# A change to a kernel

A Trainium2 kernel in Tile. Each change is traced through the code before it is run; then its result is given, and at the end why.

## The inputs

From the reference program:

~~~python
D_MODEL = 1024
BATCH = 1
SEQ = 1024
DEPTH = 1
HEAD_DIM = 64
BLOCK = 128
A_Q_HEADS = 16
A_KV_HEADS = 2
A_GROUP = A_Q_HEADS // A_KV_HEADS
A_WINDOW = 128
B_PATTERNS = ((128, 1), (512, 4), (2048, 16))
B_HEADS_PER_GROUP = 8
B_HEADS = B_HEADS_PER_GROUP * len(B_PATTERNS)
A_Q_W = A_Q_HEADS * HEAD_DIM
A_KV_W = A_KV_HEADS * HEAD_DIM
B_W = B_HEADS * HEAD_DIM
B_OUT_W = B_HEADS_PER_GROUP * HEAD_DIM
IN_W = A_Q_W + 2 * A_KV_W + 3 * B_W + 2 * D_MODEL
D_FF = -(-8 * D_MODEL // (3 * 256)) * 256
ROPE_THETA = 10000.0
LN_EPS = 1e-5
DEEPNORM_ALPHA = (2 * DEPTH) ** 0.25
DEEPNORM_BETA = (8 * DEPTH) ** -0.25
NEG_INF = -1e30
kernel_name = "hybrid_swa_sink_dilated_gated_deepnorm_adaln"
_drawn_inputs = setup_inputs
def setup_inputs(seed: int = 0) -> dict:
    key = jax.random.key(seed)
    ks = jax.random.split(key, 20)
    f32 = jnp.float32
    nrm = lambda k, shape, scale: jax.random.normal(k, shape, f32) * scale
    x = jax.random.normal(ks[0], (BATCH, SEQ, D_MODEL), f32)
    c = jax.random.normal(ks[1], (BATCH, D_MODEL), f32)
    offset = jax.random.randint(ks[2], (BATCH, 1), 0, 1024, dtype=jnp.int32)
    positions = offset + jnp.arange(SEQ, dtype=jnp.int32)[None, :]
    return {
        "x": x,
        "c": c,
        "positions": positions,
        "w_ada": nrm(ks[3], (DEPTH, D_MODEL, 6 * D_MODEL), 0.1 * D_MODEL ** -0.5),
        "b_ada": nrm(ks[4], (DEPTH, 6 * D_MODEL), 0.01),
        "w_in": nrm(ks[5], (DEPTH, D_MODEL, IN_W), D_MODEL ** -0.5),
        "sinks": nrm(ks[6], (DEPTH, A_Q_HEADS), 1.0),
        "w_branch_a": nrm(ks[7], (DEPTH, A_Q_W, D_MODEL), A_Q_W ** -0.5),
        "w_branch_b": nrm(ks[8], (DEPTH, B_OUT_W, D_MODEL), B_OUT_W ** -0.5),
        "w_o": nrm(ks[9], (DEPTH, D_MODEL, D_MODEL), DEEPNORM_BETA * D_MODEL ** -0.5),
        "ln1_g": 1.0 + nrm(ks[10], (DEPTH, D_MODEL), 0.02),
        "ln1_b": nrm(ks[11], (DEPTH, D_MODEL), 0.02),
        "w_gate_up": nrm(ks[12], (DEPTH, D_MODEL, 2 * D_FF), D_MODEL ** -0.5),
        "w_down": nrm(ks[13], (DEPTH, D_FF, D_MODEL), DEEPNORM_BETA * D_FF ** -0.5),
        "ln2_g": 1.0 + nrm(ks[14], (DEPTH, D_MODEL), 0.02),
        "ln2_b": nrm(ks[15], (DEPTH, D_MODEL), 0.02),
    }
def setup_inputs(seed=0):
    import zlib
    import numpy as np
    out = dict(_drawn_inputs(seed))
    spreads = {}
    factors = {'b_ada': 7.675,
     'sinks': 8.0,
     'ln1_g': 2.804,
     'ln1_b': 2.72,
     'ln2_g': 2.873,
     'ln2_b': 2.865}
    for name, (base, spread) in spreads.items():
        noise = np.random.default_rng([zlib.crc32(name.encode()), seed]).standard_normal(out[name].shape)
        drawn = base * np.exp(spread * noise) if base else spread * noise
        out[name] = __import__('jax').numpy.asarray(drawn.astype(out[name].dtype))
    for name, factor in factors.items():
        out[name] = (out[name] * factor).astype(out[name].dtype)
    return out
~~~

## The kernel

This version passes the check below. Parts that the changes do not touch are left out, as marked.

~~~python
import math
from contextlib import ExitStack
import numpy as np
import concourse.bass as bass
import concourse.tile as tile
from concourse import mybir
from concourse._compat import with_exitstack
F32 = mybir.dt.float32
F32R = mybir.dt.float32r
I32 = mybir.dt.int32
AF = mybir.ActivationFunctionType
OP = mybir.AluOpType
PSUM = bass.MemoryType.PSUM
DRAM = bass.MemoryType.DRAM
P = 128
T = 1024
D = 1024
KC = D // P
HD = 64
NB = T // P
TH = T // 2
A_PAIRS = 8
B_PAIRS = 4
B_DIL = (1, 4, 16)
D_FF = 2816
NF = D_FF // P
ALPHA = 2.0 ** 0.25
EPS = 1e-5
NEG = -1e30
QS = HD ** -0.5
TWO_PI = (6.28125, 0.0019350051879882812, 3.0199159819567866e-07)
PI_F = 3.1415925
ROUND = 12582912.0
SWAP16 = [(i + 16) % 32 for i in range(32)]
class Weights:
    def __init__(self, nc, pool, raw_bufs=3):
        self.nc, self.pool, self.ahead = nc, pool, raw_bufs
        self.jobs, self.raws, self.done, self.sent, self.used = [], {}, [], 0, 0
        self.limit = None
    def add(self, src, kh, scale=None, dest=None):
        self.jobs.append((src, kh, scale, dest))
    def send(self):
        while self.sent < min(len(self.jobs), len(self.done) + self.ahead):
            raw = self.pool.tile([P, 512], F32, name="w_raw", tag="w_raw", bufs=self.ahead)
            self.nc.sync.dma_start(raw, self.jobs[self.sent][0])
            self.raws[self.sent] = raw
            self.sent += 1
    def step(self):
        i = len(self.done)
        if i >= (len(self.jobs) if self.limit is None else self.limit):
            return
        self.send()
        _, kh, scale, dest = self.jobs[i]
        raw = self.raws.pop(i)
        if scale is not None:
            self.nc.gpsimd.tensor_tensor(raw, raw, scale(), op=OP.mult)
        if dest is None:
            hi, lo = [self.pool.tile([P, 512], F32R, name=s, tag=s, bufs=4) for s in ("w_hi", "w_lo")]
        else:
            hi, lo = dest()
        self.nc.scalar.activation(hi, raw, AF.Copy)
        self.nc.vector.tensor_tensor(lo, raw, hi, op=OP.subtract)
        self.done.append((hi, lo, kh))
        self.send()
    def prepare(self, pieces):
        while len(self.done) < min(self.used + pieces, len(self.jobs)):
            self.step()
    def take(self, pieces):
        self.prepare(pieces)
        got = self.done[self.used:self.used + pieces]
        self.used += pieces
        kh = got[0][2]
        n = 512 // kh
        return lambda k: [got[k // kh][s][:, (k % kh) * n:(k % kh + 1) * n] for s in range(2)]
@with_exitstack
def decoder_layer(ctx: ExitStack, tc: tile.TileContext, I, out, dbg=None):
    nc = tc.nc
    dbg = dbg or {}
    const = ctx.enter_context(tc.tile_pool(name="const", bufs=1))
    wpool = ctx.enter_context(tc.tile_pool(name="wpool", bufs=2))
    bigu = ctx.enter_context(tc.tile_pool(name="bigu", bufs=8))
    dram = ctx.enter_context(tc.tile_pool(name="dram", bufs=1, space=DRAM))
    ctx.enter_context(tc.manual_schedule())
    c_raw = const.tile([P, KC], F32, name="c_raw")
    nc.sync.dma_start(c_raw, I["c"])
    b_pp = const.tile([P, 48], F32, name="b_pp")
    ident = const.tile([P, P], F32, name="ident")
    ones = const.tile([P, P], F32, name="ones")
    nc.vector.memset(ones, 1.0)
    def split(hi, lo, src):
        nc.scalar.activation(hi, src, AF.Copy)
        nc.vector.tensor_tensor(lo, src, hi, op=OP.subtract)
    c_act = const.tile([P, KC], F32, name="c_act")
    nc.scalar.activation(c_act, c_raw, AF.Exp, scale=-1.0)
# ... lines 95 to 97 left out
    def wide(name, pool, halves=(0, 1)):
        ts = {(s, t, k): pool.tile([P, 4, TH], F32R, name=f"{name}{s}{t}{k}", tag="big")
              for t in halves for k in range(2) for s in range(2)}
        return lambda s, t, k: ts[s, t, k // 4][:, k % 4]
    u = wide("u", bigu)
    gates = {}
    def mac(ps, w, m, first, last):
        nc.tensor.matmul(ps, w[0], m[0], start=first, stop=False)
        nc.tensor.matmul(ps, w[0], m[1], start=False, stop=False)
        nc.tensor.matmul(ps, w[1], m[0], start=False, stop=last)
    ws = Weights(nc, wpool)
    EARLY = 3
    def add_chunk(src, pieces, kh, scale=None, dest=None):
        for i in range(pieces):
            ws.add(src[:, i * 512:(i + 1) * 512], kh, scale, dest)
# ... lines 113 to 134 left out
    late, wd_t, pools = {}, {}, {"bigu": bigu}
    def pair_dest(store, key, pool, name):
        def dest():
            if key not in store:
                store[key] = [pools[pool(key)].tile([P, 2, D], F32R, name=name, tag="big"), 0]
            hl, c = store[key]
            store[key][1] += 1
            return hl[:, 0, c * 512:(c + 1) * 512], hl[:, 1, c * 512:(c + 1) * 512]
        return dest
    for eh in range(2):
# ... lines 145 to 147 left out
    ws.limit = len(ws.jobs)
# ... lines 149 to 155 left out
    tab = ph1.enter_context(tc.tile_pool(name="tab", bufs=1, side="right"))
    ps_pj = ph1.enter_context(tc.tile_pool(name="ps_pj", bufs=2, space=PSUM))
    ps_s = ph1.enter_context(tc.tile_pool(name="ps_s", bufs=2, space=PSUM))
    ps_t = ph1.enter_context(tc.tile_pool(name="ps_t", bufs=2, space=PSUM))
    ps_o = ph1.enter_context(tc.tile_pool(name="ps_o", bufs=2, space=PSUM))
    cos_t = tab.tile([P, T], F32, name="cos_t")
    sin_t = tab.tile([P, T], F32, name="sin_t")
    mask = tab.tile([P, 3, P], F32, name="mask")
    mask_c = tab.tile([P, P], F32, name="mask_c")
    sinks = tab.tile([P, 16], F32, name="sinks")
    freq = tab.tile([P, 3], F32, name="freq")
    oa_d = dram.tile([A_PAIRS, P, T], F32, name="oa_d")
    ob_d = dram.tile([B_PAIRS, P, T], F32, name="ob_d")
    ga_d = dram.tile([KC, P, T], F32, name="ga_d")
    st_d = dram.tile([B_PAIRS, 3, 2, 2, T], F32, name="st_d")
    wt_d = dram.tile([B_PAIRS, 3, 2, T], F32, name="wt_d")
    wa_d = dram.tile([A_PAIRS, 2, T], F32, name="wa_d")
    h_d = dram.tile([NF, P, T], F32, name="h_d")
    early = {}
    with tc.tile_pool(name="pro", bufs=2) as pro:
        wa_t, xt_t, raw_t, early_w, acc_t = {}, {}, {}, {}, {}
        on_pe = (4, 0, 0, 1, 1, 1, 1, 1)
        def fetch(j):
            wa_t[j] = pro.tile([P, KC, 2 * P], F32, name="wa", bufs=3)
            for k in (0, 4):
                nc.sync.dma_start(wa_t[j][:, k:k + 4].rearrange("p a b -> p (a b)"),
                                  I["w_ada_m"][j][:, k * 2 * P:(k + 4) * 2 * P])
            xt_t[j] = pro.tile([P, T], F32, name="xt", bufs=3)
            nc.sync.dma_start(xt_t[j], I["xT"][j])
            if j < EARLY:
                raw_t[j] = pro.tile([P, T], F32, name="e_raw", bufs=2)
                nc.sync.dma_start(raw_t[j], I["w_in"][j])
        ps_m = ps_t.tile([P, TH], F32, name="pt")
        def ada_sum(j):
            acc_t[j] = pro.tile([P, 2 * P], F32, name="acc", bufs=2)
            k0 = on_pe[j]
            nc.vector.tensor_scalar(acc_t[j], wa_t[j][:, k0], c_act[:, k0:k0 + 1], None, op0=OP.mult)
            for k in range(k0 + 1, KC):
                nc.vector.scalar_tensor_tensor(acc_t[j], wa_t[j][:, k], c_act[:, k:k + 1], acc_t[j],
                                               op0=OP.mult, op1=OP.add)
        def ada_direct(j):
            for s in range(2):
                for k in range(on_pe[j]):
                    nc.tensor.matmul(ps_m[:, 2 * j + s:2 * j + s + 1], wa_t[j][:, k, s * P:(s + 1) * P],
                                     c_act[:, k:k + 1], start=(j == 0 and s == 0 and k == 0), stop=False,
                                     skip_group_check=True)
        def ada_rest(j):
            for s in range(2):
                nc.tensor.matmul(ps_m[:, 2 * j + s:2 * j + s + 1], acc_t[j][:, s * P:(s + 1) * P], ones[:, :1],
                                 start=False, stop=(s == 1), skip_group_check=True)
        def modulate(j):
            mod = pro.tile([P, 2], F32, name="mod", bufs=3)
            nc.vector.tensor_tensor(mod, ps_m[:, 2 * j:2 * j + 2], b_pp[:, j:j + 9:8], op=OP.add)
            nc.vector.tensor_scalar(mod[:, 1:2], mod[:, 1:2], 1.0, None, op0=OP.add)
            ut = pro.tile([P, T], F32, name="ut", bufs=2)
# ... lines 211 to 218 left out
        def first_macs(j):
            todo = [(e, k) for e in range(min(j + 1, EARLY)) for k in ([j] if j > e else range(j + 1))]
            def high(e, k):
                for t in range(2):
                    for i, w in enumerate(early_w[e][k]):
                        nc.tensor.matmul(early[e][t], w, u(0, t, k), start=(k == 0 and i == 0), stop=False,
                                         skip_group_check=True)
            def low(e, k):
                for t in range(2):
                    nc.tensor.matmul(early[e][t], early_w[e][k][0], u(1, t, k), start=False, stop=(k == KC - 1),
                                     skip_group_check=True)
# ... lines 230 to 233 left out
        def table_steps():
            ang = pro.tile([P, T], F32, name="ang", bufs=1)
            pb = [ps_s.tile([P, TH], F32, name="s") for _ in range(2)]
# ... lines 237 to 242 left out
            turn = pro.tile([P, T], F32, name="turn", bufs=1)
# ... lines 244 to 257 left out
        pos_i = pro.tile([1, T], I32, name="pos_i", bufs=1)
# ... lines 259 to 262 left out
        pos_f = pro.tile([1, T], F32, name="pos_f", bufs=1)
# ... lines 264 to 268 left out
        for j in range(KC):
# ... lines 270 to 288 left out
            if j < EARLY:
                hl = [pro.tile([P, T], F32R, name=s, bufs=EARLY) for s in ("e_hi", "e_lo")]
# ... lines 291 to 293 left out
                early[j] = [pool.tile([P, TH], F32, name=("pj", "s", "po")[j]) for _ in range(2)]
# ... lines 295 to 299 left out
        for _ in tables:
            pass
    att = ph1.enter_context(tc.tile_pool(name="att", bufs=2, side="right", reuse_waits="tile"))
    mask_a, mask_b = mask[:, 0:3:2], mask[:, 1:3]
    later = []
    def soon(n, fn):
        later.append([n, fn])
    def tick():
        for x in later:
            x[0] -= 1
        for x in [x for x in later if x[0] <= 0]:
            later.remove(x)
            x[1]()
    def flush():
        while later:
            tick()
    def gemm_u(ps, w, steps=(1, 5)):
        n = 0
        for t in range(2):
            for k in range(KC):
                mac(ps[t], w(k), (u(0, t, k), u(1, t, k)), k == 0, k == KC - 1)
                if k % 2:
                    if n in steps:
                        ws.step()
                    n += 1
                    yield t if k == KC - 1 else None
    def project(e, evacuate):
        if e in early:
            ps = early.pop(e)
            for t in range(2):
                evacuate(t, ps[t])
            return
        w = ws.take(2)
        ps = [ps_pj.tile([P, TH], F32, name="pj") for _ in range(2)]
        for t in gemm_u(ps, w):
            if t is not None:
                evacuate(t, ps[t])
            yield
    def by_residue(ap, r):
        return ap.rearrange("p (j r) -> p r j", r=r)
    def residue_half(ap, r, t):
        jn = TH // r
        return ap.rearrange("p (r j) -> p r j", r=r)[:, :, t * jn:(t + 1) * jn]
    def rotary(e, r, then):
        res = att.tile([P, T], F32, name="o", bufs=4) if e == 2 else att.tile([P, T], F32, name="r", bufs=1)
        def evacuate(t, ps):
            a = att.tile([P, TH], F32, name="ra", bufs=2)
            b = att.tile([P, TH], F32, name="rb", bufs=2)
            s = slice(t * TH, (t + 1) * TH)
            nc.vector.tensor_tensor(a, ps, cos_t[:, s], op=OP.mult)
            nc.vector.stream_shuffle(b, ps, SWAP16)
            eng = nc.vector if t and e < EARLY else nc.gpsimd
            eng.tensor_tensor(b, b, sin_t[:, s], op=OP.mult)
            eng.tensor_tensor(residue_half(res, r, t), by_residue(a, r), by_residue(b, r), op=OP.add)
            if t:
                then(res)
        return project(e, evacuate)
    LO, HI = slice(0, 64), slice(64, 128)
    def q_stacks(e, r, box):
        def stack(res, h):
            own, other = ((LO, HI), (HI, LO))[h]
            q = att.tile([P, T], F32R, name="qs", bufs=4)
            nc.scalar.activation(q[own], res[own], AF.Copy)
            nc.vector.tensor_tensor(q[other], res[own], q[own], op=OP.subtract)
            box.setdefault("q", []).append(q)
        def then(res):
            for h in range(2):
                soon(2 + h + (4 if e < EARLY else 0), lambda h=h: stack(res, h))
        return rotary(e, r, then)
    def k_stacks(e, r, both, box):
        def stack(res, h):
            own, other = ((LO, HI), (HI, LO))[h]
            kh = att.tile([P, T], F32R, name="kh", bufs=4)
# ... lines 373 to 376 left out
            if both or not los:
                los.append(att.tile([P, T], F32R, name="kl", bufs=2))
# ... lines 379 to 383 left out
        def then(res):
            for h in range(2):
                soon(2 + h + (2 if e < EARLY else 0), lambda h=h: stack(res, h))
        return rotary(e, r, then)
    def values(e, r, box):
        vt = att.tile([P, T], F32, name="vt", bufs=1)
        box["v"] = v = att.tile([P, NB, P], F32, name="v", bufs=2)
        def turn(h):
            pt = ps_t.tile([P, 4, P], F32, name="pt")
            for i in range(4):
                nc.tensor.transpose(pt[:, i, :], vt[:, (4 * h + i) * P:(4 * h + i + 1) * P], ident)
            nc.vector.tensor_copy(v[:, 4 * h:4 * h + 4, :], pt)
        def evacuate(t, ps):
            nc.scalar.activation(residue_half(vt, r, t), by_residue(ps, r), AF.Copy)
            if t:
                soon(2, lambda: turn(0))
                soon(3, lambda: turn(1))
        return project(e, evacuate)
    def scores(un, qr):
        box, prev, st = un["box"], un["prev"], un["st"]
        probs = att.tile([P, 2, 2, 2, P], F32, name="probs", bufs=2)
        un["probs", qr] = probs
        khs, kls = (box["kh"], box["kl"]) if "kv" not in un else ([kv_a["kh"][un["kv"]]] * 2, [kv_a["kl"][un["kv"]]] * 2)
        pss = [ps_s.tile([P, 2, 2, P], F32, name="s") for _ in range(2)]
# ... lines 408 to 418 left out
        mx = att.tile([P, 2, 2], F32, name="mx", bufs=3)
# ... lines 420 to 429 left out
    def exponentials(un, qr):
        prev, st, probs = un["prev"], un["st"], un["probs", qr]
        for h in range(2):
            for i in range(2):
                b = 2 * qr + i
                pr = probs[:, h, i, 0 if prev(b) else 1:]
                nc.scalar.activation(pr, pr, AF.Exp, bias=st[:, 0, h, b:b + 1], accum_out=st[:, 1, h, b:b + 1])
    def slots_of(un, b0, b1):
        slots = []
        for b in range(b0, b1):
            if un["prev"](b):
                slots.append((b, b - 1))
            slots.append((b, b))
        return slots
    def turn_probs(un, qr):
        probs, half = un.pop(("probs", qr)), qr // 2
        if qr % 2 == 0:
            un["pts", half] = att.tile([P, 2, 8, P], F32, name="ptsb", bufs=2)
# ... lines 448 to 450 left out
        for h in range(2):
            if not (h and together):
                pt = ps_t.tile([P, 4, P], F32, name="pt")
# ... lines 454 to 460 left out
    def weigh(un, half):
        slots = slots_of(un, 4 * half, 4 * half + 4)
        jobs, i = [], 0
# ... lines 464 to 468 left out
        po = ps_o.tile([P, TH], F32, name="po")
        pts = un.pop(("pts", half))
        if half == 0:
            un["o"] = att.tile([P, T], F32, name="o", bufs=4)
# ... lines 473 to 479 left out
    def tok(ap, r):
        return ap.rearrange("p (r j) -> p j r", r=r)
    def nat(ap, r):
        return ap.rearrange("p (j r) -> p j r", r=r)
    def send_stats(un):
        p, g = un["b"]
        pt = ps_t.tile([P, 4, P], F32, name="pt")
        nc.tensor.transpose(pt[:32, 0, :], un["st"].rearrange("p a h b -> p (a h b)"), ident)
        sr = att.tile([32, P], F32, name="sr", bufs=2)
        nc.vector.tensor_copy(sr, pt[:32, 0, :])
        nc.sync.dma_start(st_d[p, g].rearrange("a h (b q) -> (a h b) q", q=P), sr)
    outs, sums = {}, {}
    def keep_sums(un):
        p, st = un["a"], un["st"]
        es = att.tile([P, 2, NB], F32, name="es", bufs=2)
        for h in range(2):
            nc.scalar.activation(es[:, h], st[:, 0, h], AF.Exp, bias=un["sink"](h))
        nc.vector.tensor_tensor(es, es, st[:, 1], op=OP.add)
        nc.vector.reciprocal(es, es)
        sums["es", p] = es
    def send_sums(p):
        es = sums.pop(("es", p))
        pt = ps_t.tile([P, 4, P], F32, name="pt")
        nc.tensor.transpose(pt[:16, 0, :], es.rearrange("p h b -> p (h b)"), ident)
        sr = att.tile([32, P], F32, name="sr", bufs=2)
        nc.vector.tensor_copy(sr[:16], pt[:16, 0, :])
        side(p)[0].dma_start(wa_d[p].rearrange("h (b q) -> (h b) q", q=P), sr[:16])
    def fetch_bcast(key, src):
        wb = att.tile([P, T], F32, name="wb", bufs=1) if key != A_PAIRS - 1 else att.tile([P, T], F32, name="vt", bufs=1)
        for h in range(2):
            side(key)[0].dma_start(wb[h * 64:(h + 1) * 64], src[h:h + 1].to_broadcast([64, T]))
        sums[key] = wb
    def side(p):
        return (nc.gpsimd, nc.gpsimd) if p == A_PAIRS - 1 else (nc.sync, nc.vector)
    def scale_a(p):
        o = outs.pop(p)
        side(p)[1].tensor_tensor(o, o, sums.pop(p), op=OP.mult)
        side(p)[0].dma_start(oa_d[p], o)
        if "oa" in dbg:
            nc.sync.dma_start(dbg["oa"][p], o)
    def combine_load(p):
        buf = att.tile([P, T], F32, name="cst", bufs=1)
        sums[p] = buf
        st = buf[:16, :6 * P].rearrange("p (g s q) -> p g s q", g=3, s=2)
        for g, r in enumerate(B_DIL):
            for s in range(2):
                for h in range(2):
                    src = st_d[p, g, s, h].rearrange("(r b j) -> b r j", r=r, b=NB)
                    nc.sync.dma_start(st[h * 8:(h + 1) * 8, g, s].rearrange("p (r j) -> p r j", r=r), src)
# ... lines 529 to 546 left out
    def combine_apply(p, g):
        og, o0, r = outs[p, g], outs[p, 0], B_DIL[g]
        nc.vector.tensor_tensor(og, og, sums.pop((p, g)), op=OP.mult)
        if g:
            nc.vector.tensor_tensor(nat(o0, r), nat(o0, r), tok(og, r), op=OP.add)
        if g == 2:
            nc.sync.dma_start(ob_d[p], o0)
            if "ob" in dbg:
                nc.sync.dma_start(dbg["ob"][p], o0)
# ... lines 556 to 565 left out
    def sigmoid_half(dst, ps):
        nc.scalar.activation(dst, ps, AF.Tanh, scale=0.5)
        nc.vector.tensor_scalar(dst, dst, 0.5, 0.5, op0=OP.mult, op1=OP.add)
    def stream():
# ... lines 570 to 581 left out
        for dc in tail_gates:
            g = att.tile([P, T], F32, name="r", bufs=1)
# ... lines 584 to 589 left out
    def pump(upto):
        while progress[0] < min(upto, total):
            next(flow)
            progress[0] += 1
            tick()
    def unit(n):
        return units[n] if 0 <= n < len(units) else {}
# ... lines 597 to 617 left out
    LEAD = 6
    subs = [(un, qr) for un in units for qr in range(4)]
    pump(ends[0] + LEAD + 2)
    for s in range(len(subs) + 2):
# ... lines 622 to 624 left out
        at = lambda x: pump(min(int(start + (stop - start) * (i + x) / 4), total - 1))
        if s < len(subs):
            un, qr = subs[s]
            if qr == 0:
                un["st"] = att.tile([P, 2, 2, NB], F32, name="st", bufs=3)
# ... lines 630 to 647 left out
    for _ in flow:
# ... lines 649 to 657 left out
    zp = ctx.enter_context(tc.tile_pool(name="zp", bufs=2, side="right", reuse_waits="tile"))
    misc = ctx.enter_context(tc.tile_pool(name="misc", bufs=1, side="right", reuse_waits="tile"))
    pools["low"] = low = ctx.enter_context(tc.tile_pool(name="low", bufs=6, reuse_waits="tile"))
    ph2b = ExitStack()
    mix = ph2b.enter_context(tc.tile_pool(name="mix", bufs=2, reuse_waits="tile"))
    ps2x = ExitStack()
    ps_2 = ps2x.enter_context(tc.tile_pool(name="ps_2", bufs=8, space=PSUM, reuse_waits="tile"))
    merged = [zp.tile([P, 4, T], F32, name="zt", tag="zt") for _ in range(2)]
    def mrg(dc, t):
        return merged[dc // 4][:, dc % 4, t * TH:(t + 1) * TH]
    o_src = [oa_d[p] for p in range(A_PAIRS)] + [ob_d[p] for p in range(B_PAIRS)]
    o_raws, o_sent = [], [0]
    def send_parts(upto):
        while o_sent[0] < min(upto, len(o_src)) and len(o_raws) < 2:
            raw = mix.tile([P, T], F32, name="o_raw", bufs=2)
            nc.sync.dma_start(raw, o_src[o_sent[0]])
            o_raws.append(raw)
            o_sent[0] += 1
    def o_parts(b):
        parts = []
        for k in range(4):
            send_parts(4 * b + 4)
            hl = low.tile([P, 2, T], F32R, name="o_hl", tag="big")
            split(hl[:, 0], hl[:, 1], o_raws.pop(0))
            parts.append(hl)
        return parts
    shsc = misc.tile([P, 2, KC], F32, name="shsc")
    def ada_steps():
        for m in (2, 3, 4, 5):
            acc = mix.tile([P, T], F32, name="acc", bufs=1)
            raws = {}
            for k in range(KC + 1):
                if k < KC:
                    raws[k] = mix.tile([P, T], F32, name="a_raw", bufs=2)
# ... lines 692 to 698 left out
            if m in (2, 5):
                gt = (mix if m == 2 else misc).tile([P, T], F32, name=f"gate{m}", bufs=1)
                nc.sync.dma_start(gt, I["b_ada"][:, m * D:(m + 1) * D].to_broadcast([P, D]))
                for t in range(2):
                    s = slice(t * TH, (t + 1) * TH)
                    ps = ps_2.tile([P, TH], F32, name="p2")
# ... lines 705 to 708 left out
            else:
                ps = ps_2.tile([P, TH], F32, name="p2")
# ... lines 711 to 717 left out
    def make_gate(i, *steps):
        g = mix.tile([P, T], F32, name="gt", bufs=2)
        gts[i] = g
        if i in made_early:
            nc.sync.dma_start(g, ga_d[i - 8])
            return
        ps = [ps_2.tile([P, TH], F32, name="p2") for _ in range(2)]
        for n, t in enumerate(gemm_u(ps, ws.take(2), *steps)):
            if n % 4 == 2:
                next(ada, None)
            if t is not None:
                sigmoid_half(g[:, t * TH:(t + 1) * TH], ps[t])
    def merge(b, dc, t, ps, g):
        m = mrg(dc, t)
        if b == 0:
            nc.scalar.activation(m, ps, AF.Copy)
        elif b == 1:
            nc.vector.tensor_tensor(m, m, ps, op=OP.add)
            nc.gpsimd.tensor_tensor(m, m, g[:, t * TH:(t + 1) * TH], op=OP.mult)
        else:
            tmp = mix.tile([P, TH], F32, name="gy", tag="half", bufs=4)
            nc.vector.tensor_tensor(tmp, ps, g[:, t * TH:(t + 1) * TH], op=OP.mult)
            nc.gpsimd.tensor_tensor(m, m, tmp, op=OP.add)
    mg = None
    send_parts(2)
    def split_merged(dcs):
        for dc in dcs:
            for t in range(2):
                split(mg(0, t, dc), mg(1, t, dc), mrg(dc, t))
                if "mg" in dbg:
                    nc.sync.dma_start(dbg["mg"][dc * P:(dc + 1) * P, t * TH:(t + 1) * TH], mrg(dc, t))
    for kind, i in order:
# ... lines 750 to 762 left out
        ps = [ps_2.tile([P, TH], F32, name="p2") for _ in range(2)]
        for n, (t, k) in enumerate([(t, k) for t in range(2) for k in range(4)] if dc not in (0, KC - 1) else
# ... lines 765 to 767 left out
            if n == 3:
                ws.step()
        if dc == 3:
            send_parts(len(o_src))
        for t in range(2):
            merge(b, dc, t, ps[t], gts.get(i))
# ... lines 774 to 777 left out
    for _ in ada:
        pass
    def norm_params(n):
        gb = misc.tile([P, 2, D], F32, name="gb", tag="gb")
        for i, s in enumerate("gb"):
            nc.sync.dma_start(gb[:, i], I[f"ln{n}_{s}"].to_broadcast([P, D]))
        return gb
    bst = {}
    def half_stats(tb, eh):
        if eh == 0:
            bst[tb] = misc.tile([P, 2, 6], F32, name="bst", bufs=3)
        nc.vector.bn_stats(bst[tb][:, eh], zrow(tb)[:, eh * 512:(eh + 1) * 512])
    def moments(tb):
        mv = misc.tile([P, 2], F32, name="bmv", bufs=3)
        nc.vector.bn_aggr(mv, bst.pop(tb))
        rs = misc.tile([P, 2], F32, name="brs", bufs=3)
        nc.vector.tensor_scalar(rs[:, 0:1], mv[:, 1:2], EPS, None, op0=OP.add)
        nc.scalar.activation(rs[:, 0:1], rs[:, 0:1], AF.Sqrt)
        return mv, rs
    def norm_quick(tb, gb, dst=None):
        z = zrow(tb)
        mv, rs = moments(tb)
        nc.vector.scalar_tensor_tensor(z, z, mv[:, 0:1], gb[:, 0], op0=OP.subtract, op1=OP.mult)
        nc.vector.reciprocal(rs[:, 0:1], rs[:, 0:1])
        for c in ((slice(0, D),) if dst is None else (slice(0, 512), slice(512, D))):
            nc.vector.scalar_tensor_tensor(z[:, c], z[:, c], rs[:, 0:1], gb[:, 1, c], op0=OP.mult, op1=OP.add)
            if dst is not None:
                nc.sync.dma_start(dst[tb * P:(tb + 1) * P, c], z[:, c])
    def norm_shared(tb, gb, dst):
        z = zrow(tb)
        mv, rs = moments(tb)
        nc.vector.reciprocal(rs[:, 0:1], rs[:, 0:1])
        nc.vector.scalar_tensor_tensor(rs[:, 1:2], mv[:, 0:1], -1.0, rs[:, 0:1], op0=OP.mult, op1=OP.mult)
        nc.scalar.activation(z, z, AF.Identity, bias=rs[:, 1:2], scale=rs[:, 0:1])
        def finish():
            nc.vector.tensor_tensor(z, z, gb[:, 0], op=OP.mult)
            nc.gpsimd.tensor_tensor(z, z, gb[:, 1], op=OP.add)
            nc.sync.dma_start(dst[tb * P:(tb + 1) * P], z)
        return finish
    gb1 = norm_params(1)
    zt = [zp.tile([P, 4, T], F32, name="zt", tag="zt") for _ in range(2)]
    def zrow(tb):
        return zt[tb // 4][:, tb % 4, :]
    def m_blk(k, tb):
        c = slice((tb % 4) * P, (tb % 4 + 1) * P)
        return mg(0, tb // 4, k)[:, c], mg(1, tb // 4, k)[:, c]
    xr_t, XB = {}, (4, 2)
    def fetch_x(tb, eh, pool):
        xr_t[tb, eh] = pool.tile([P, 512], F32, name="xr", tag="half" if eh == 0 else "xr", bufs=XB[eh])
        nc.sync.dma_start(xr_t[tb, eh], I["x"][tb * P:(tb + 1) * P, eh * 512:(eh + 1) * 512])
    def residual(ps, tb, eh):
        nc.vector.scalar_tensor_tensor(zrow(tb)[:, eh * 512:(eh + 1) * 512], xr_t.pop((tb, eh)), ALPHA, ps,
                                       op0=OP.mult, op1=OP.add)
    banks = [ps_2.tile([P, TH], F32, name="p2") for _ in range(NB)]
    for tb in range(XB[0]):
        fetch_x(tb, 0, mix)
    for kp in range(4):
        w = ws.take(2)
        for k2 in range(2):
            k = 2 * kp + k2
            for tb in range(NB):
                mac(banks[tb], m_blk(k, tb), w(k2), k == 0, k == KC - 1)
                if tb == 1 or (tb == 5 and k >= 2):
                    ws.step()
    for tb in range(NB):
        residual(banks[tb], tb, 0)
        if tb + XB[0] < NB:
            fetch_x(tb + XB[0], 0, mix)
    w_late = [ws.take(2) for _ in range(4)]
    ps2x.close()
    ph2b.close()
    gx = ctx.enter_context(tc.tile_pool(name="gx", bufs=2, side="right", reuse_waits="tile"))
    x2_ctx = ExitStack()
    x2p = x2_ctx.enter_context(tc.tile_pool(name="x2p", bufs=1, side="right", reuse_waits="tile"))
    ps_f = ctx.enter_context(tc.tile_pool(name="ps_f", bufs=6, space=PSUM, reuse_waits="tile"))
    ps_x = ctx.enter_context(tc.tile_pool(name="ps_x", bufs=2, space=PSUM, reuse_waits="tile"))
    lnpp = misc.tile([P, 2, KC], F32, name="lnpp")
# ... lines 855 to 857 left out
    def normalize(tb):
        z = zrow(tb)
        mv, rs = moments(tb)
        nc.vector.reciprocal(rs[:, 0:1], rs[:, 0:1])
        nc.vector.scalar_tensor_tensor(rs[:, 1:2], mv[:, 0:1], -1.0, rs[:, 0:1], op0=OP.mult, op1=OP.mult)
        nc.scalar.activation(z, z, AF.Identity, bias=rs[:, 1:2], scale=rs[:, 0:1])
    def gain(tb):
        nc.gpsimd.tensor_tensor(zrow(tb), zrow(tb), gb1[:, 0], op=OP.mult)
        nc.gpsimd.tensor_tensor(zrow(tb), zrow(tb), gb1[:, 1], op=OP.add)
    def turned(dst, t, dc):
        px = ps_x.tile([P, 4, P], F32, name="px")
        for i in range(4):
            nc.tensor.transpose(px[:, i, :], zt[t][:, i, dc * P:(dc + 1) * P], ident)
        nc.scalar.activation(dst, px.rearrange("p a b -> p (a b)"), AF.Identity,
                             bias=lnpp[:, 1, dc:dc + 1], scale=lnpp[:, 0, dc:dc + 1])
    B = {}
    def operand(name, pool):
        B[name] = [pool.tile([P, 4, TH], F32R, name=f"{name}{s}", tag="big") for s in ("h", "l")]
    def split_to(name, k, src, eng=None):
        hi, lo = B[name]
        nc.scalar.activation(hi[:, k], src, AF.Copy)
        (eng or nc.vector).tensor_tensor(lo[:, k], src, hi[:, k], op=OP.subtract)
    raw11 = low.tile([P, 4, TH], F32, name="raw11", tag="big")
    raw21 = x2p.tile([P, 4, TH], F32, name="raw21")
    def early_input(dc):
        name, raw, k = ("b11", raw11, dc) if dc < 4 else ("b21", raw21, dc - 4)
        if name not in B:
            operand(name, bigu)
        turned(raw[:, k], 0, dc)
        split_to(name, k, raw[:, k], nc.gpsimd)
    raws, sums_w, ready = {}, {}, []
    def g_load(p, both=True):
        r1 = gx.tile([P, T], F32, name="r1", bufs=2)
        nc.sync.dma_start(r1, I["w_gate_up"][p])
        r2 = None
        if both:
            r2 = gx.tile([P, T], F32, name="r2", bufs=2)
            nc.sync.dma_start(r2, I["w_gate_up"][NF + p])
        raws[p] = (r1, r2)
    H0, H1 = slice(0, 512), slice(512, 1024)
    def g_sums(p, step):
        r1, r2 = raws[p]
        tt = nc.gpsimd.tensor_tensor
        if step == 0:
            s1 = gx.tile([P, 512], F32, name="s1", bufs=1)
            s2 = gx.tile([P, 512], F32, name="s2", bufs=1)
            sums_w[p] = (s1, s2)
            tt(s1, r2[:, H0], r2[:, H1], op=OP.add)
        elif step == 1:
            tt(sums_w[p][1], sums_w[p][0], r1[:, H0], op=OP.subtract)
        elif step == 2:
            tt(r2[:, H0], r1[:, H0], r2[:, H0], op=OP.subtract)
        else:
            tt(r1[:, H1], r1[:, H1], sums_w[p][1], op=OP.subtract)
    PRODUCTS = ("b11", "b21", "t2", "t1", "t3", "b22", "t4")
    def g_source(p, i):
        r1, r2 = raws[p]
        return (lambda: r1[:, H0], lambda: r1[:, H1], lambda: sums_w[p][1], lambda: sums_w[p][0],
                lambda: r2[:, H0], lambda: r1[:, H1], lambda: r2[:, H1])[i]()
    def g_split(p, i):
        hi, lo = [wpool.tile([P, 512], F32R, name=s, tag=s, bufs=4) for s in ("w_hi", "w_lo")]
        split(hi, lo, g_source(p, i))
        ready.append((hi, lo))
    def product(ps, i, first):
        hi, lo = ready.pop(0)
        b = B[PRODUCTS[i]]
        for k in range(4):
            c = slice(k * P, (k + 1) * P)
            for n, (w, m) in enumerate(((hi, b[0]), (hi, b[1]), (lo, b[0]))):
                nc.tensor.matmul(ps, w[:, c], m[:, k], start=first and k == 0 and n == 0, stop=k == 3 and n == 2,
                                 skip_group_check=True)
    EARLY_PAIRS = 3
    INPUT_AT = {5: (2, 4, 6), 6: (1, 3, 5), 7: (2, 5)}
    input_dc = iter(range(KC))
    fetch_x(0, 1, x2p)
    fetch_x(1, 1, x2p)
    for tb in range(NB):
        half_stats(tb, 0)
        ps = ps_f.tile([P, TH], F32, name="pf")
# ... lines 937 to 940 left out
        residual(ps, tb, 1)
        if tb + 2 < NB:
            fetch_x(tb + 2, 1, x2p)
        half_stats(tb, 1)
        normalize(tb)
        if tb == 3:
            g_load(0, False)
            g_load(1, False)
        if tb in (4, 5):
            g_split(tb - 4, 0)
            g_split(tb - 4, 1)
    g_load(2, False)
    acc = {}
    for p in range(EARLY_PAIRS):
        acc[p] = [ps_f.tile([P, TH], F32, name="pf") for _ in range(2)]
    operand("t2", bigu)
    operand("t1", bigu)
    operand("t3", low)
    operand("b22", low)
    def late_input(k):
        r12, r22, t1, t2 = [x2p.tile([P, TH], F32, name=n) for n in ("r12", "r22", "rt1", "rt2")]
        turned(r12, 1, k)
        turned(r22, 1, k + 4)
        nc.vector.tensor_tensor(t1, r12, raw11[:, k], op=OP.subtract)
        nc.vector.tensor_tensor(t2, r22, t1, op=OP.subtract)
        split_to("t2", k, t2)
        split_to("t1", k, t1)
        nc.gpsimd.tensor_tensor(r12, r22, r12, op=OP.subtract)
        nc.gpsimd.tensor_tensor(raw21[:, k], raw21[:, k], t2, op=OP.subtract)
        split_to("b22", k, r22)
        split_to("t3", k, r12)
    late_input(0)
    for p in range(EARLY_PAIRS):
        for i in range(2):
            product(acc[p][i], i, True)
            if p == 0:
                g_split(2, i)
            if (p, i) in ((0, 1), (1, 0), (1, 1)):
                late_input({(0, 1): 1, (1, 0): 2, (1, 1): 3}[p, i])
            if (p, i) == (1, 0):
                g_load(0)
                g_load(1)
    operand("t4", low)
    for k in range(4):
        split_to("t4", k, raw21[:, k])
    x2_ctx.close()
    ev = ctx.enter_context(tc.tile_pool(name="ev", bufs=1, side="right", reuse_waits="tile"))
    jobs = [(p, i) for p in range(NF) for i in range(2 if p < EARLY_PAIRS else 0, 7)]
    prepared = [0]
    for step in range(3):
        g_sums(0, step)
    def g_prepare(upto):
        while prepared[0] < min(upto, len(jobs)):
            p, i = jobs[prepared[0]]
            if i == 5:
                g_sums(p, 3)
            g_split(p, i)
            prepared[0] += 1
    ws.limit = None
    groups = [3] * 6 + [4]
    hs, h_raw = {}, {}
    def h_load(f):
        h_raw[f] = gx.tile([P, T], F32, name="h_raw", tag="r1" if f % 2 else "r2", bufs=2)
        nc.sync.dma_start(h_raw[f], h_d[f])
    def h_prepare(f):
        hs[f] = pools[down_pool(f)].tile([P, 2, T], F32R, name="h", tag="big")
        split(hs[f][:, 0], hs[f][:, 1], h_raw.pop(f))
    n = 0
    for p in range(NF):
        ps = dict(zip("ab", acc.pop(p))) if p in acc else {}
        s, g = {}, [None, None]
        kept = lambda name: ev.tile([P, TH], F32, name=name)
        for i in range(7):
            if (p, i) in jobs:
                g_prepare(n + 3)
            bank = "abacaca"[i]
            if bank not in ps:
                ps[bank] = ps_f.tile([P, TH], F32, name="pf")
            if (p, i) in jobs:
                product(ps[bank], i, i in (0, 1, 3))
                n += 1
            x = ps[bank]
            if i in (0, 2, 3, 4):
                s[i] = kept(f"c{i}")
                nc.scalar.activation(s[i], x, AF.Copy)
            if i in (1, 5):
                t = i // 5
                g[t] = ev.tile([P, TH], F32, name="g", bufs=4)
                nc.vector.tensor_tensor(g[t], s[0 if i == 1 else 2], x, op=OP.add)
                nc.scalar.activation(g[t], g[t], AF.Silu)
            if i == 4:
                nc.gpsimd.tensor_tensor(s[4], s[4], s[3], op=OP.add)
            if i == 6:
                nc.vector.tensor_tensor(g[0], g[0], x, op=OP.mult)
# ... lines 1035 to 1037 left out
            if p + 1 < NF:
                if i == 2 and p + 1 not in (1,):
                    g_load(p + 1)
                if i in (3, 4, 5):
                    g_sums(p + 1, i - 3)
            else:
                if i == 1:
                    h_load(0)
                    h_load(1)
                if i in (2, 3, 4):
                    h_prepare(i - 2)
                    if i < 4:
                        h_load(i)
                    ws.step()
                    ws.step()
            if i == 6 and p < NB:
                gain(p)
    gb2 = norm_params(2)
    f0, ends, nxt = 0, [], 3
    for gi, n in enumerate(groups):
        fs = range(f0, f0 + n)
        f0 += n
        last = gi == len(groups) - 1
        todo = [] if last else list(range(f0, f0 + groups[gi + 1]))
        for f in todo[:2]:
            if f not in h_raw:
                h_load(f)
        for tb in range(NB):
            c = slice(tb * P, (tb + 1) * P)
            if todo and tb % 2 == 0 or len(todo) > 3 - tb // 2 and todo:
                f = todo.pop(0)
                h_prepare(f)
                ws.step()
                ws.step()
                if len(todo) > 1:
                    h_load(todo[1])
            for eh in range(2):
                es = slice(eh * 512, (eh + 1) * 512)
                pd = ps_f.tile([P, TH], F32, name="pf")
                for i, f in enumerate(fs):
                    wd, h = wd_t[f][0], hs[f]
                    mac(pd, (h[:, 0, c], h[:, 1, c]), (wd[:, 0, es], wd[:, 1, es]), i == 0, i == n - 1)
                z = zrow(tb)[:, es]
                nc.vector.scalar_tensor_tensor(z, z, ALPHA if gi == 0 else 1.0, pd, op0=OP.mult, op1=OP.add)
                if last:
                    half_stats(tb, eh)
                    if eh == 0 and tb:
                        ends.pop(0)()
            if last:
                if tb == NB - 1:
                    norm_quick(tb, gb2, out)
                else:
                    ends.append(norm_shared(tb, gb2, out))
def _chunks(w, kc):
    n = w.shape[1] // P
    return np.ascontiguousarray(w.reshape(kc, P, n, P).transpose(2, 1, 0, 3).reshape(n, P, kc * P))
def _layout(a):
    x = a["x"][0]
    w_in = a["w_in"][0]
    half = np.arange(HD // 2)
    perm = np.concatenate([half[:16], half[:16] + 32, half[16:], half[16:] + 32])
    def rot(w):
        return w.reshape(D, -1, HD)[:, :, perm].reshape(D, -1)
# ... lines 1101 to 1142 left out
def kernel(**inputs):
# ... lines 1144 to 1148 left out
    for name, a in arrays.items():
        a = np.ascontiguousarray(a)
        feed[f"in_{name}"] = a
        aps[name] = nc.dram_tensor(f"in_{name}", a.shape, mybir.dt.from_np(a.dtype), kind="ExternalInput").ap()
    out = nc.dram_tensor("out", (T, D), F32, kind="ExternalOutput").ap()
# ... lines 1154 to 1158 left out
~~~

## The check

Each version is built for the chip and then run in the instruction-level simulator with its race detector on. The run must end, and the outputs must be finite and agree with the reference within bounds. A version can fail by a data race, a semaphore race, a deadlock, NaN or inf, wrong values, a read of memory that it has not written, or a refusal by the build. The simulator fills memory that was never written with NaN and refuses most reads of bytes that still belong to an earlier tile. Tile gives a tile its slot at its first write; tiles of one tag take their slots in the order in which the code first writes them, while other ready work may be reordered; a deadlock over slots is found when the kernel is built.

## Change 1, to the kernel above

~~~diff
--- before.py
+++ after.py
@@ -40,7 +40,7 @@
     def add(self, src, kh, scale=None, dest=None):
         self.jobs.append((src, kh, scale, dest))
     def send(self):
-        while self.sent < min(len(self.jobs), len(self.done) + self.ahead):
+        while self.sent < min(len(self.jobs) if self.limit is None else self.limit, len(self.done) + self.ahead):
             raw = self.pool.tile([P, 512], F32, name="w_raw", tag="w_raw", bufs=self.ahead)
             self.nc.sync.dma_start(raw, self.jobs[self.sent][0])
             self.raws[self.sent] = raw
@@ -821,9 +821,9 @@
     def m_blk(k, tb):
         c = slice((tb % 4) * P, (tb % 4 + 1) * P)
         return mg(0, tb // 4, k)[:, c], mg(1, tb // 4, k)[:, c]
-    xr_t, XB = {}, (4, 2)
+    xr_t, XB = {}, (4, 6)
     def fetch_x(tb, eh, pool):
-        xr_t[tb, eh] = pool.tile([P, 512], F32, name="xr", tag="half" if eh == 0 else "xr", bufs=XB[eh])
+        xr_t[tb, eh] = pool.tile([P, 512], F32, name="xr", tag="half" if eh == 0 else "r", bufs=XB[eh])
         nc.sync.dma_start(xr_t[tb, eh], I["x"][tb * P:(tb + 1) * P, eh * 512:(eh + 1) * 512])
     def residual(ps, tb, eh):
         nc.vector.scalar_tensor_tensor(zrow(tb)[:, eh * 512:(eh + 1) * 512], xr_t.pop((tb, eh)), ALPHA, ps,
@@ -949,46 +949,56 @@
         if tb in (4, 5):
             g_split(tb - 4, 0)
             g_split(tb - 4, 1)
-    g_load(2, False)
+        if tb == 5:
+            g_load(2, False)
+            g_load(0)
+        if tb == 6:
+            for step in range(3):
+                g_sums(0, step)
     acc = {}
     for p in range(EARLY_PAIRS):
         acc[p] = [ps_f.tile([P, TH], F32, name="pf") for _ in range(2)]
-    operand("t2", bigu)
-    operand("t1", bigu)
-    operand("t3", low)
-    operand("b22", low)
+    for name, pool in (("t2", bigu), ("t1", bigu), ("t3", low), ("b22", low)):
+        operand(name, pool)
+    raw_t2 = low.tile([P, 4, TH], F32, name="raw_t2", tag="big")
+    late = {}
     def late_input(k):
-        r12, r22, t1, t2 = [x2p.tile([P, TH], F32, name=n) for n in ("r12", "r22", "rt1", "rt2")]
+        r12, r22 = [wpool.tile([P, TH], F32, name="w_raw", tag="w_raw", bufs=3) if k == 3 else
+                    x2p.tile([P, TH], F32, name="r", tag="r", bufs=6) for _ in range(2)]
         turned(r12, 1, k)
         turned(r22, 1, k + 4)
-        nc.vector.tensor_tensor(t1, r12, raw11[:, k], op=OP.subtract)
-        nc.vector.tensor_tensor(t2, r22, t1, op=OP.subtract)
-        split_to("t2", k, t2)
-        split_to("t1", k, t1)
-        nc.gpsimd.tensor_tensor(r12, r22, r12, op=OP.subtract)
-        nc.gpsimd.tensor_tensor(raw21[:, k], raw21[:, k], t2, op=OP.subtract)
-        split_to("b22", k, r22)
-        split_to("t3", k, r12)
-    late_input(0)
-    for p in range(EARLY_PAIRS):
-        for i in range(2):
-            product(acc[p][i], i, True)
-            if p == 0:
-                g_split(2, i)
-            if (p, i) in ((0, 1), (1, 0), (1, 1)):
-                late_input({(0, 1): 1, (1, 0): 2, (1, 1): 3}[p, i])
-            if (p, i) == (1, 0):
-                g_load(0)
-                g_load(1)
-    operand("t4", low)
-    for k in range(4):
-        split_to("t4", k, raw21[:, k])
-    x2_ctx.close()
-    ev = ctx.enter_context(tc.tile_pool(name="ev", bufs=1, side="right", reuse_waits="tile"))
+        late[k] = r12, r22
+        nc.vector.tensor_tensor(raw11[:, k], r12, raw11[:, k], op=OP.subtract)
+        nc.vector.tensor_tensor(raw_t2[:, k], r22, raw11[:, k], op=OP.subtract)
+        split_to("t2", k, raw_t2[:, k])
+    def late_rest(name, k):
+        r12, r22 = late[k]
+        if name == "t1":
+            split_to("t1", k, raw11[:, k])
+            nc.gpsimd.tensor_tensor(r12, r22, r12, op=OP.subtract)
+        elif name == "t3":
+            split_to("t3", k, r12)
+            nc.gpsimd.tensor_tensor(raw21[:, k], raw21[:, k], raw_t2[:, k], op=OP.subtract)
+        elif name == "b22":
+            split_to("b22", k, r22)
+        else:
+            split_to("t4", k, raw21[:, k])
+    product(acc[0][0], 0, True)
+    g_split(2, 0)
+    product(acc[0][1], 1, True)
+    g_split(2, 1)
+    g_load(1)
+    for k, (p, i) in enumerate(((1, 0), (1, 1), (2, 0), (2, 1))):
+        late_input(k)
+        if k:
+            late_rest("t1", k - 1)
+        product(acc[p][i], i, True)
+        if k == 1:
+            g_split(0, 2)
+    late_rest("t1", 3)
+    g_split(0, 3)
     jobs = [(p, i) for p in range(NF) for i in range(2 if p < EARLY_PAIRS else 0, 7)]
-    prepared = [0]
-    for step in range(3):
-        g_sums(0, step)
+    prepared = [2]
     def g_prepare(upto):
         while prepared[0] < min(upto, len(jobs)):
             p, i = jobs[prepared[0]]
@@ -996,7 +1006,6 @@
                 g_sums(p, 3)
             g_split(p, i)
             prepared[0] += 1
-    ws.limit = None
     groups = [3] * 6 + [4]
     hs, h_raw = {}, {}
     def h_load(f):
@@ -1008,10 +1017,20 @@
     n = 0
     for p in range(NF):
         ps = dict(zip("ab", acc.pop(p))) if p in acc else {}
+        if p == 1:
+            x2_ctx.close()
+            ev = ctx.enter_context(tc.tile_pool(name="ev", bufs=1, side="right", reuse_waits="tile"))
         s, g = {}, [None, None]
-        kept = lambda name: ev.tile([P, TH], F32, name=name)
+        def kept(name):
+            if p:
+                return ev.tile([P, TH], F32, name=name, bufs=4 if name == "g" else 1)
+            if not g[0]:
+                return wpool.tile([P, TH], F32, name="w_raw", tag="w_raw", bufs=3)
+            return x2p.tile([P, TH], F32, name="r", tag="r", bufs=6)
         for i in range(7):
-            if (p, i) in jobs:
+            if p == 0 and i == 2:
+                late_rest("t3", 0)
+            elif (p, i) in jobs:
                 g_prepare(n + 3)
             bank = "abacaca"[i]
             if bank not in ps:
@@ -1020,13 +1039,20 @@
                 product(ps[bank], i, i in (0, 1, 3))
                 n += 1
             x = ps[bank]
-            if i in (0, 2, 3, 4):
+            if i in (0, 2):
+                g[i // 2] = kept("g")
+                nc.scalar.activation(g[i // 2], x, AF.Copy)
+            if p == 0 and i == 2:
+                for k in range(1, 4):
+                    late_rest("t3", k)
+                operand("t4", low)
+                g_prepare(n + 2)
+            if i in (3, 4):
                 s[i] = kept(f"c{i}")
                 nc.scalar.activation(s[i], x, AF.Copy)
             if i in (1, 5):
                 t = i // 5
-                g[t] = ev.tile([P, TH], F32, name="g", bufs=4)
-                nc.vector.tensor_tensor(g[t], s[0 if i == 1 else 2], x, op=OP.add)
+                nc.vector.tensor_tensor(g[t], g[t], x, op=OP.add)
                 nc.scalar.activation(g[t], g[t], AF.Silu)
             if i == 4:
                 nc.gpsimd.tensor_tensor(s[4], s[4], s[3], op=OP.add)
@@ -1035,12 +1061,18 @@
                 nc.vector.tensor_tensor(g[1], g[1], s[4], op=OP.mult)
                 for t in range(2):
                     nc.sync.dma_start(h_d[p][:, t * TH:(t + 1) * TH], g[t])
+            if p == 0 and i in (3, 4):
+                for k in range(4):
+                    late_rest({3: "b22", 4: "t4"}[i], k)
             if p + 1 < NF:
-                if i == 2 and p + 1 not in (1,):
+                if i == (2 if p >= EARLY_PAIRS - 1 else 0) and p:
                     g_load(p + 1)
-                if i in (3, 4, 5):
-                    g_sums(p + 1, i - 3)
+                if i in ((3, 4, 5) if p >= EARLY_PAIRS else (2, 3, 4)):
+                    g_sums(p + 1, i - (3 if p >= EARLY_PAIRS else 2))
             else:
+                if i == 0:
+                    ws.limit = None
+                    ws.send()
                 if i == 1:
                     h_load(0)
                     h_load(1)
@@ -1050,8 +1082,8 @@
                         h_load(i)
                     ws.step()
                     ws.step()
-            if i == 6 and p < NB:
-                gain(p)
+            if i == 6 and EARLY_PAIRS <= p < EARLY_PAIRS + NB:
+                gain(p - EARLY_PAIRS)
     gb2 = norm_params(2)
     f0, ends, nxt = 0, [], 3
     for gi, n in enumerate(groups):
~~~

### Trace

1. Hunks in order.
- `send`: prefetch into tag `w_raw` (wpool, 3 slots) is capped at `self.limit`.
- `XB`, `fetch_x`: second-half x tiles move to tag `r` of x2p, 6 slots of [P, 512] fp32.
- tb loop: `g_load(2, False)` and `g_load(0)` at tb 5 (tags `r1`, `r2`, 2 slots each); `g_sums(0, 0..2)` at tb 6 (`s1`, `s2`, one slot each).
- Operands and `late_input`: new `raw_t2` (low, tag `big`); r12 and r22 in tag `r`, or `w_raw` for k = 3; t1 is formed in place in `raw11`; `late_rest` defers four splits; the first two early products now come before `late_input(0)`; `prepared = [2]`.
- `ws.limit = None` moves to p = 21, i = 0, with `ws.send()`.
- p loop: x2p closes and `ev` opens at p = 1; `kept` picks the pool; `g` takes the copies; `operand("t4", low)` at p = 0, i = 2; `g_load`, `g_sums`, `gain` are retimed.

2. Tag `r1`, two slots: does a load wait on a reader that depends on it? Write order: A = `g_load(0, False)` and B = `g_load(1, False)` at tb 3; C = `g_load(2, False)` and D = `g_load(0)` at tb 5; E = `g_load(1)`; F = `g_load(2)` at p = 1, i = 0 (`i == (2 if p >= EARLY_PAIRS - 1 else 0) and p`). A is read by `g_split(0, 0..1)` at tb 4 and B by `g_split(1, 0..1)` at tb 5, both before C and D are written. E follows `g_split(2, 1)`, the last reader of C. F needs D free; D's last reader is `g_split(0, 5)`, prepared in p = 0. `raws[2]` is C for `g_split(2, 0..1)` and F for `g_sums(2, ...)` at p = 1, i = 2, 3, 4. At p = 2, i = 2, `g_load(3)` takes E's slot after `g_split(1, 5)`. No cycle here.

3. `s1`/`s2`, one slot each. `g_sums(1, 0)` now runs at p = 0, i = 2 and rewrites `s1`, `g_sums(1, 1)` at i = 3 rewrites `s2`. Readers for p = 0: `g_split(0, 2)` (s2) and `g_split(0, 3)` (s1) before the loop, and `g_sums(0, 3)` (s2) when job (0, 5) is prepared. At i = 2, n becomes 1 and `g_prepare(3)` does job 2 = (0, 4). At i = 3 the head call `g_prepare(n + 3)` = 4 does job 3 = (0, 5) with `g_sums(0, 3)`, ahead of the tail's `g_sums(1, 1)` on the same GpSimd queue. For p = 1, job (1, 2) is index 5, prepared at p = 0, i = 5 (n = 3), after step 1 at i = 3; job (1, 3) at i = 6; job (1, 4) at p = 1, i = 2, after step 2. At p = 2: n = 10 at i = 2; job (2, 5) is index 13, prepared at the head of i = 3 (n = 11, upto 14), before `g_sums(3, 1)`. `g_sums(3, 0)` follows `g_load(3)` in the same trip. Job (3, 0) is index 15, prepared at i = 5 (n = 13). The single slots turn over in a workable order.

4. `ready` order and `w_hi`/`w_lo`, 4 slots. After tb 5: (0,0), (0,1), (1,0), (1,1). Two products pop (0,0), (0,1), each followed by a split (2,0), (2,1). The k loop pops (1,0), (1,1), then `g_split(0, 2)`, then (2,0), (2,1), then `g_split(0, 3)`. `ready` enters the loop as [(0,2), (0,3)], matching `prepared = [2]`. Never more than four are live.

5. Values. `raw11[:, k]` becomes r12 − raw11 = t1; its old value went into b11 through `early_input`, whose call sits in left-out lines 937 to 940. `raw_t2` = r22 − t1. `late_rest("t1")` sets r12 = r22 − r12 after both VectorE reads, and `t3` splits it; t3 also forms raw21 − t2 for t4 before the t4 splits at i = 4. Products need t1 at i = 3, t3 at i = 4, b22 at i = 5 (split after i = 3), t4 at i = 6 (split after i = 4). Each is written in time. `g[0]` is copied from bank a at i = 0 and gets bank b at i = 1; `g[1]` is copied at i = 2 and gets bank c at i = 5, as before.

6. Tag `r`, six slots. The eight xr tiles are read by `residual`; then r12/r22 for k = 0, 1, 2 fill all six. In p = 0, `kept`: at i = 0 `g[0]` is None, so the tile is the third `w_raw`. `g[1]` at i = 2 needs an `r` slot: r12 of k = 0, whose last reader `late_rest("t3", 0)` runs at the head of i = 2. `s[3]` and `s[4]`: r12 of k = 1, 2 are free after the t3 splits at i = 2, but r22 of k = 0 lives until the b22 split at the tail of i = 3, after the ScalarE copy into `s[3]`. A strict round-robin would deadlock there; the slot is given at first write from those free, so `s[3]` takes a freed r12 slot. Closed on that rule.

7. Tag `w_raw`, three slots. `ws.limit = len(ws.jobs)` is set after the jobs up to line 147; the capped `send` leaves no prefetched raw waiting once those are stepped. r12, r22 of k = 3 and `g[0]` use all three and are done by p = 0, i = 6. `ws.send()` at p = 21 then fills three free slots. `step` returns at the limit, so no unsent raw is popped.

8. Pool `low`, tag `big`, six slots. Tiles written here: raw11, raw_t2, t3 hi/lo, b22 hi/lo, t4 hi/lo: eight. raw11 is free after `late_rest("t1", 3)`; raw_t2 after the GpSimd op of `late_rest("t3", 3)` at i = 2. At i = 2: raw_t2 and t3 ×2; at i = 3: t3, b22; at i = 4: six live. That fits. Pool `bigu`, 8 slots: b11, b21, t2, t1 make eight, with `mg` earlier; the pools of `mg` and the `late` weight tiles are in left-out lines 145 to 147 and 750 to 762. Their readers are the tb-loop matmuls, finished before `late_input`, and raw_t2 is first written after them.

9. Space. x2p was xr 4 + raw21 8 + four tiles 8 = 20 KiB; it is now 6 × 2 + 8 = 20 KiB. `ev` loses c0 and c2: 12 KiB. No growth.

10. Pool close at p = 1. All `r` readers and raw21 are traced in p = 0; the DMA of `g[1]` to `h_d[0]` may be in flight, and `ev` is opened with `reuse_waits="tile"` as before. For p ≥ 1, `g` takes two of four slots a trip; `if not g[0]` sees only None or is skipped for p > 0, but at p = 0, i = 2 it tests a tile's truth value; the Trainium skill does not say how that evaluates.

11. PSUM. `ps_f`, 6 banks: acc holds six; bank c at p = 0, i = 3 takes bank b, freed by the add at i = 1. `gain` runs at p = 3..10 for tb 0..7, after every `turned` read of `zt` and before the down loop. GpSimd operands are all SBUF.

12. No fault is certain. The riskiest new accesses are `s[3]` in tag `r`, closed by `late_rest("t3", k)` at i = 2 freeing two slots, and the eight tiles through `low`, closed by the same calls. A slot deadlock at build remains the likeliest failure. The forecast is a pass.

Verdict before the run: it passes the check (chance of passing: 66 in 100).

### Result

The version passed the check. It also gave the right result on a Trainium2 chip.

## Why change 1 passed

A near version deadlocked:

~~~text
DeadlockException: Deadlock detected!
Tile w_raw_10633 (needed by I-10640, InstActivation from kernel.py::871) is waiting for a slot of tag 'w_raw' (without tag= or offset=, a tile's tag is its name) of pool 'wpool' (bufs=3); all of that tag's slots are held by w_raw_10010, w_raw_10027, w_raw_9992.
If the tiles on a line above must be live at the same time, raise bufs= for their tag or give some of them another tag.
  line 1184, in kernel: with tile.TileContext(nc) as tc:
~~~

From that version to this one:

~~~diff
--- before.py
+++ after.py
@@ -41,5 +41,5 @@
         self.jobs.append((src, kh, scale, dest))
     def send(self):
-        while self.sent < min(len(self.jobs), len(self.done) + self.ahead):
+        while self.sent < min(len(self.jobs) if self.limit is None else self.limit, len(self.done) + self.ahead):
             raw = self.pool.tile([P, 512], F32, name="w_raw", tag="w_raw", bufs=self.ahead)
             self.nc.sync.dma_start(raw, self.jobs[self.sent][0])
@@ -1007,5 +1007,4 @@
             g_split(p, i)
             prepared[0] += 1
-    ws.limit = None
     groups = [3] * 6 + [4]
     hs, h_raw = {}, {}
@@ -1072,4 +1071,7 @@
                     g_sums(p + 1, i - (3 if p >= EARLY_PAIRS else 2))
             else:
+                if i == 0:
+                    ws.limit = None
+                    ws.send()
                 if i == 1:
                     h_load(0)
~~~

The tightest place is tag `w_raw` of wpool, which has three slots. The change borrows all three, for r12 and r22 of `late_input(3)` and for `g[0]` at p = 0. The rule comes from the code and the message: a tile waits until its tag has a free slot, and a prefetched raw is freed only by the `step` that splits it.

In the near version `send` ran to `min(len(self.jobs), len(self.done) + self.ahead)`. The last steps before the limit therefore prefetched three jobs past it, likely w_raw_9992, w_raw_10010 and w_raw_10027. The `ws.step()` calls that read them stand in the last trip of the p loop, whose products depend on `late_input(3)`. I-10640, the `activation` in `turned` at line 871, whose first `w_raw` destination is r12 of `late_input(3)`, waited for a slot that could not come free. That build gave no program.

The line that keeps this version right caps the bound at `self.limit`, so no raw is outstanding when `step` stops. The uncapped line also stands in the starting kernel. There only `send` took `w_raw` tiles among the printed lines, so the parked raws blocked nothing.

The trace in hindsight. Step 7 decided it: "the capped `send` leaves no prefetched raw waiting". Step 12 ranked tags `r` and `big` as riskiest and left out `w_raw`, where the near version deadlocked. Steps 5, 7 and 8 rested on left-out lines: the `early_input` call, the job list, and the pools of `mg` and the late weights. The build settles step 6, since `s[3]` got a slot of `r` without a cycle. It also settles the doubt in step 10 on `if not g[0]`, which is tested on a tile at i = 2, 3 and 4 of p = 0.

To carry over. When a change borrows slots from a prefetcher's tag, count the tiles that the prefetcher may have sent but not yet consumed at that point. Then check whether their consumers come after the borrower.
